# A change to a kernel

A Trainium2 kernel in raw Bass. Each change is traced through the code before it is run; then its result is given, and at the end why.

## The inputs

From the reference program:

~~~python
D_MODEL = 1024
BATCH = 1
SEQ = 512
DEPTH = 1
SB_HEADS = 8
SB_HEAD_DIM = 64
SB_WIDTH = SB_HEADS * SB_HEAD_DIM
MLA_HEADS = 8
MLA_NOPE_DIM = 64
MLA_ROPE_DIM = 32
MLA_V_DIM = 64
MLA_Q_RANK = 384
MLA_KV_RANK = 256
MLA_WIDTH = MLA_HEADS * MLA_V_DIM
MLA_QK_DIM = MLA_NOPE_DIM + MLA_ROPE_DIM
Q_BLOCK = 128
ROPE_BASE = 10000.0
EPS = 1e-6
SPLITS = (SB_WIDTH, SB_WIDTH, SB_WIDTH, SB_WIDTH,
          MLA_Q_RANK, MLA_KV_RANK, MLA_ROPE_DIM, MLA_WIDTH,
          D_MODEL, D_MODEL)
IN_WIDTH = int(sum(SPLITS))
SPLIT_POINTS = tuple(int(v) for v in np.cumsum(SPLITS)[:-1])
PLE_DIM = 256
MIX_WIDTH = D_MODEL
GDN_WIDTH = D_MODEL // 2
GDN_HEAD_DIM = 128
GDN_HEADS = GDN_WIDTH // GDN_HEAD_DIM
FOX_WIDTH = MIX_WIDTH - GDN_WIDTH
FOX_HEAD_DIM = 64
FOX_HEADS = FOX_WIDTH // FOX_HEAD_DIM
CONV_WIDTH = 4
CHUNK = 64
D_FF = -(-8 * D_MODEL // (3 * 256)) * 256
IN_SIZES = [3 * GDN_WIDTH, GDN_WIDTH, GDN_HEADS, GDN_HEADS, 3 * FOX_WIDTH, FOX_HEADS]
def setup_inputs(seed=0):
    out = dict(first_inputs(seed))
    for name, value in second_inputs(seed + 1).items():
        if name != "x":
            out[name + "_2"] = value
    return out
def setup_inputs(seed=0):
    import zlib
    import numpy as np
    out = dict(_drawn_inputs(seed))
    spreads = {}
    factors = {'b_ada': 7.882,
     'norm_gain': 8.0,
     'q_norm_gain': 8.0,
     'w_uq': 5.191,
     'kv_norm_gain': 8.0,
     'ple_norm_w_2': 3.625}
    for name, (base, spread) in spreads.items():
        noise = np.random.default_rng([zlib.crc32(name.encode()), seed]).standard_normal(out[name].shape)
        drawn = base * np.exp(spread * noise) if base else spread * noise
        out[name] = __import__('jax').numpy.asarray(drawn.astype(out[name].dtype))
    for name, factor in factors.items():
        out[name] = (out[name] * factor).astype(out[name].dtype)
    return out
~~~

## The kernel

This version passes the check below. Parts that the changes do not touch are left out, as marked.

~~~python
import math
from contextlib import ExitStack
import concourse.bass as bass
import numpy as np
from concourse import mybir
F32 = mybir.dt.float32
F32R = mybir.dt.float32r
I32 = mybir.dt.int32
BF16 = mybir.dt.bfloat16
ALU = mybir.AluOpType
ACT = mybir.ActivationFunctionType
AX = mybir.AxisListType
S = 512
# ... lines 14 to 17 left out
FFB = 22
EXPLN = "natural_log_exp_and_others"
SILU = "silu_and_others"
O_IDENT, O_NIDENT, O_ONES, O_NONES, O_TRI, O_COL = 0, 128, 256, 384, 512, 640
# ... lines 22 to 31 left out
RIGHT = {1: 0, 5: 1, 7: 2, 2: 3, 3: 4, 4: 5, 6: 6}
QUARTER = 128 * 4 * 128
RUN = FFB * QUARTER // 128
# ... lines 35 to 54 left out
PRODUCTS = products()
AT = {k: i for i, k in enumerate(PRODUCTS)}
# ... lines 57 to 77 left out
    def __init__(self, sem, keys, step=1):
        self.sem = sem
# ... lines 80 to 84 left out
        self.sem, self.n = sem, 0
# ... lines 86 to 91 left out
    def wait_ge(self, sem, value):
        if self.met.get(id(sem), 0) < value:
            self.met[id(sem)] = value
            self.eng.wait_ge(sem, value)
# ... lines 96 to 114 left out
HALVES = (0, 1)
# ... lines 116 to 157 left out
def build(nc, w_all, cst_d, rc_d, gc_d, rm_d, vec_d, x_d, xn_d, c_d, pos_d, ada_d, p_d, ln_d, out_d):
# ... lines 159 to 170 left out
    with top:
        def sem(n):
            return top.enter_context(nc.semaphore(n))
        def sig(n, keys=(0,), step=1):
            return Sig(sem(n), keys, step)
        def sb(stack, name, shape, dt=F32):
            return stack.enter_context(nc.sbuf_tensor(name, shape, dt))
        PB = [top.enter_context(nc.psum_tensor(f"pb{i}", [128, 512], F32)) for i in range(8)]
# ... lines 179 to 191 left out
        sq = sb(top, "sq", [128, 2, S])
        ssq = sb(top, "ssq", [128, S])
        rsb = sb(top, "rsb", [128, S])
        tmpf = sb(top, "tmpf", [128, 2, S])
        ple = nc.dram_tensor("ple_scratch", (8, 128, S), F32, kind="Internal").ap()
        sums = nc.dram_tensor("w_sums", (4, 128 * RUN), F32, kind="Internal").ap()
# ... lines 198 to 208 left out
        junk2 = rsb[:, :].bitcast(BF16)
# ... lines 210 to 236 left out
        with ExitStack() as s5:
            mhi = sb(s5, "mhi", [128, NB, S], F32R)
            mlo = sb(s5, "mlo", [128, NB, S], F32R)
            ssq2 = sb(s5, "ssq2", [128, S])
# ... lines 241 to 276 left out
        NM, X = fk, fv
        with ExitStack() as hs:
            hlo3 = sb(hs, "hlo3", [128, NB, S], F32R)
        k2.close()
        with ExitStack() as fw:
            xq4 = sb(fw, "xq4", [128, 4, 3, 256])
            sb(fw, "pad5", [128, 26112])
            xqs = sb(fw, "xqs", [128, 2, 6, 256])
# ... lines 285 to 292 stand in the diff
        with ExitStack() as fd:
            hhi4 = sb(fd, "hhi4", [128, NB, S], F32R)
            hlo4 = sb(fd, "hlo4", [128, NB, S], F32R)
            opBh, opBl, opCh, opCl = (sb(fd, n, [128, FK, 256], F32R) for n in ("opBh", "opBl", "opCh", "opCl"))
            xt0, xt1, xt2 = (sb(fd, f"xt{t_}", [128, D]) for t_ in range(3))
        with ExitStack() as fs:
            sb(fs, "pad8", [128, 43, 256])
# ... lines 300 to 316 left out
        nat = rsb[:, :].rearrange("p (a b) -> p a b", a=4)
        fP5, fPT5 = (x[:, :, :].rearrange("p a b -> p (a b)").rearrange("p (a b) -> p a b", b=S) for x in (fP, fPT))
        l2sq = [sq[:, 0, :], sq[:, 1, :], cbt2[:, 0, :], cbt2[:, 1, :]] + [fP5[:, k, :] for k in range(4)]
        l2rt = [tmpf[:, 0, :], tmpf[:, 1, :]] + [fPT5[:, k, :] for k in range(5)] + [fP5[:, 4, :]]
        EG = [fP5[:, h, :] for h in range(4)]
        SD = [sq[:, 0, :], sq[:, 1, :], cbt2[:, 0, :], cbt2[:, 1, :]]
        KD = [tmpf[:, 0, :], tmpf[:, 1, :], fPT5[:, 0, :], fPT5[:, 1, :]]
# ... lines 324 to 326 left out
        pp_, sg_ = tmpf, ssq
        squares = [ssq[:, :]] + [x[:, i, :] for x, i in ((sq, 0), (sq, 1), (sq, 0), (sq, 1), (tmpf, 0), (tmpf, 1), (sq, 0))]
        U, W = X, NM
# ... lines 330 to 334 left out
        p5d, hg = sq, sq
        dump = [x[:, :].bitcast(BF16)[:, 512 * k:512 * k + 512] for x in (ssq, rsb) for k in range(2)]
        s5 = (bcst[:, :, :].rearrange("p a b -> p (a b)").bitcast(F32), cst[:, O_NONES:O_NONES + 256])
# ... lines 338 to 363 left out
        def weights_of(name, idx):
# ... lines 365 to 367 left out
            hi, lo = (x.rearrange("p (k n) -> p k n", k=kb) for x in split_at(w, kb * n))
            return hi, lo, w
# ... lines 370 to 384 left out
        def quarter(kind, q, u):
            at = QOFF + (q * FFB + u) * QUARTER
            src = sums[q, u * QUARTER:(u + 1) * QUARTER] if kind == "sum" else w_all[at:at + QUARTER]
# ... lines 388 to 410 left out
        def inverse(pr, p0=0, p1=128):
            return X[p0:p1, pr, :].rearrange("p (a b) -> p a b", a=8)
        def turned(pr, p0=0, p1=128):
            return X[p0:p1, 2 + pr, :].rearrange("p (a b) -> p a b", a=8)
# ... lines 415 to 434 left out
        PROD = sig("pe_prod", PRODUCTS)
# ... lines 436 to 448 left out
        RSQ = sig("act_rsqrt", [(k, s_) for k in ("x", "cq", "kv", "r1", "n12", *range(8), "ffn", "ple2", "ple0", "fin2", "fin0", "fin1")
                                for s_ in ("ln", "exp")])
# ... lines 451 to 459 left out
        NRM = sig("pe_nrm", ("cq", "kv", "r1", "n12", *range(8), "ffn", "columns", *(("x", i) for i in range(8)),
# ... lines 461 to 480 left out
        TXR = sig("dve_txr", [(r, m) for r in "ow" for m in range(8)])
        G12, ALX, ROW1, LG1, LG2, ROW2 = (
            sig(n) for n in ("dve_g12", "act_al", "dve_row1", "dve_lg1", "act_lg2", "dve_row2"))
        FQK, TX1B, ROWT = sig("dve_fqk", range(8)), sig("dve_tx1b", range(8)), sig("pe_rowt")
        NAT, COL1, COLS, FV = sig("dve_nat"), sig("dve_col1"), sig("act_cols"), sig("act_fv", (0, 1))
        CZERO, CVE, GQ = sig("pool_czero"), sig("dve_cve", range(12)), sig("dve_gq", range(12))
        FV2, CBM, CB = sig("dve_fv2", (3, 2)), sig("pe_cb", range(8)), sig("cb_read", range(8))
        GQS, GZ, GZS = sig("act_gqs", range(12)), sig("dve_gz", range(4)), sig("act_gzs", range(4))
# ... lines 489 to 506 stand in the diff
        OPH, OPL = sig("act_op", PARTS), sig("dve_op", PARTS)
        H4H, H4L = sig("act_h4", range(8)), sig("dve_h4", range(8))
        PGT, FIN = sig("act_pgt", range(len(UNITS))), sig("dve_fin", ("first", (2, 0), (2, 1), (3, 0), (3, 1), "gain0", "gain1", 0, (1, 1)))
        DTAIL = sig("dve_tail", [(k, i) for i in range(len(UNITS)) for k in ("m", "x")])
        ROOTS = [(2, "sums"), (0, "sums"), (2, "sum"), (3, "sum"), (0, "sum"), (1, "all")]
        RF = sig("dve_rf", ROOTS)
# ... lines 513 to 523 left out
        def used(w):
            name, idx = PLAN[w][:2]
            if name == "st":
                return PROD(PRODUCTS[2 * idx + 1])
# ... lines 528 to 532 left out
        def sync_program(e):
            S_ = Queue(e)
            loaded = [0]
            def load(upto):
                while loaded[0] < min(upto, len(PLAN)):
                    i = loaded[0]
                    if i == len(PLAN) - 1:
                        S_.wait_ge(*FV_(("late", 1)))
# ... lines 541 to 601 left out
        def pool_program(e):
# ... lines 603 to 617 left out
            for step_ in (2048.0, 1.0):
                G.wait_ge(*GPS.tick())
                e.tensor_scalar(rn[:, :], ang[:, :], 1 / (2 * math.pi * step_), 12582912.0, ALU.mult, ALU.add
# ... lines 621 to 623 left out
                for pt in parts:
# ... lines 625 to 627 left out
                    e.tensor_tensor(ang[:, :], ang[:, :], rk[:, :], ALU.add).then_inc(GPS.sem, 1)
# ... lines 629 to 633 left out
            e.tensor_tensor(krs[64:96, :], tmpf[64:96, 0, :], tmpf[64:96, 1, :], ALU.add).then_inc(ROPED.sem, 1)
            done = [0]
            def sum_step(out, src, add, run=RUN):
                for c in range(0, run, 2048):
# ... lines 638 to 641 left out
                    if add:
                        e.dma_start(o, i, accum_op=ALU.add).then_inc(SUMS[n % 3].sem, 16)
# ... lines 644 to 657 left out
            G.wait_ge(*RSQ(("n12", "exp")))
# ... lines 659 to 689 left out
        def tensor_program(e):
            T = Queue(e)
            free = [[] for _ in range(8)]
            def mm(out, lhs, rhs, start, stop):
                return e.matmul(out, lhs, rhs, start=start, stop=stop, skip_group_check=True)
# ... lines 695 to 697 left out
            def mm3(out, lh, ll, rh, rl, start, stop):
                mm(out, lh, rl, start, False)
                mm(out, ll, rh, False, False)
                return mm(out, lh, rh, False, stop)
            def project(name, idx, m, b, act, q=0, n0=0, k0=0, start=True, stop=True, mark=None):
                hi, lo, w = weights_of(name, idx)
# ... lines 704 to 708 left out
                for k in range(kn):
                    T.wait_ge(*LO(key(k0 + k)))
# ... lines 711 to 715 left out
            def project_group(chs, act, order=range(8), split=True, between=None, alone=0):
                ah, al, key = act
                order = list(order)
                def high(name, idx, m, b, k):
                    hi, lo, w = weights_of(name, idx)
# ... lines 721 to 729 left out
                def low(name, idx, m, b, k):
                    hi, lo, w = weights_of(name, idx)
# ... lines 732 to 751 left out
            def project_nat(name, banks, act, between=None):
                ah, al, key = act
                for c in range(4):
                    if c == 2 and between is not None:
                        between()
                    hi, lo, w = weights_of(name, c)
# ... lines 758 to 789 left out
            for m in range(8):
                f, t_ = m // 4, m % 4
                hi, lo, w = weights_of("pp", f)
# ... lines 793 to 904 left out
            hi, lo, w = weights_of("uv", 0)
# ... lines 906 to 1185 left out
            for pr in PAIRS:
                T.wait_ge(*VD(("x", 5, pr)))
                bank(4 * pr)
                for j in range(8):
                    t = mm(PB[4 * pr][64:128, 64 * j:64 * j + 64], beside(NM, pr)[:, j, :], inverse(pr, 0, 64)[:, j, :], True, True)
# ... lines 1191 to 1193 left out
            for pr in PAIRS:
# ... lines 1195 to 1197 left out
                for j in range(8):
                    t = mm(PB[4 * pr + 2][0:64, 64 * j:64 * j + 64], prod(pr, 64, 128)[:, j, :], diag(Y, pr, 1)[:, j, :], True, True)
                t.then_inc(PD.sem, 1)
                free[4 * pr + 2] = [AD(("y", 6, pr))]
            def inv_u(t_):
                b = GB["u", t_]
                bank(b)
                for h in range(4):
                    t = mm(PB[b][:, 128 * h:128 * h + 128], hh(Y, h, t_), hh(VBN, h, t_), True, True)
# ... lines 1207 to 1216 left out
            def chunk_state(c):
                bank(2 + c % 2)
                for h in range(4):
                    t = mm(PB[2 + c % 2][:, 128 * h:128 * h + 128], hh(KDEC, h, c), news(c)[:, 128 * h:128 * h + 128],
# ... lines 1221 to 1223 left out
            def chunk_out(c):
                for h in range(4):
                    t = mm(PB[4 + c % 2][:, 128 * h:128 * h + 128], hh(QKT, h, c), news(c)[:, 128 * h:128 * h + 128],
# ... lines 1227 to 1247 left out
            for c in range(1, 4):
# ... lines 1249 to 1251 left out
                for h in range(4):
                    t = mm(PB[c % 2][:, 128 * h:128 * h + 128], hh(W, h, c), st2[:, c % 2, 128 * h:128 * h + 128], True, True)
# ... lines 1254 to 1256 left out
                for h in range(4):
                    mm(PB[4 + c % 2][:, 128 * h:128 * h + 128], hh(gq, h, c), st2[:, c % 2, 128 * h:128 * h + 128], h == 0, False)
# ... lines 1259 to 1268 left out
            for m in range(8):
                if m > 3:
                    project("wo2", m, 128, m, oact)
                free[m] = [TXR(("w", m))]
            def product(p_, u):
                hi, lo, w = weights_of("st", AT[p_, u] // 2)
                k0, x = 4 * (AT[p_, u] % 2), RIGHT[p_]
                b = FF_BANK[p_] + 4 * (u % 2)
                T.wait_ge(*WLO(w))
                if p_ in (1, 5):
                    bank(b)
                elif p_ in (6, 2):
# ... lines 1281 to 1300 stand in the diff
                    t = mm(PB[6][:, t_:t_ + 1], rsb[:, 128 * t_:128 * t_ + 128], ident[:, 0:1], True, True)
                t.then_inc(NRM.sem, 1)
                free[6] = [FV_(("columns", 0))]
            def turn_in(i):
                t_, f = BLOCKS[i]
                bank(TURN_BANK[i % 2])
                for k in range(4):
                    t = e.transpose(PB[TURN_BANK[i % 2]][:, 128 * k:128 * k + 128], hh(xT, 4 * f + k, t_), ident)
                t.then_inc(NRM.sem, 1)
                free[TURN_BANK[i % 2]] = [FA(("x_in", i))]
            def turn_back(i):
                b = BACK_BANK[i % 4]
                bank(b)
                T.wait_ge(*FV_(("x_d", i)))
# ... lines 1315 to 1318 left out
            for s_, (p_, j) in enumerate(DOWN):
                n = DOWN_P.index(p_)
                hi, lo, w = weights_of("dn", s_ // 2)
# ... lines 1322 to 1329 left out
                if j == 0:
                    if p_ == 6:
                        T.wait_ge(*FA(("seed_d", 1)))
                    if p_ in (7, 3):
                        T.wait_ge(*FV_(("third", 1)))
                    if p_ == 4:
                        T.wait_ge(*FV_(("late", 1)))
                for tb in range(2):
# ... lines 1338 to 1341 left out
                    t = mm3(PB[b][:, :], oph[n % 3][:, j, c], opl[n % 3][:, j, c], hi[:, s_ % 2, :], lo[:, s_ % 2, :],
                            j == 0 and p_ in (1, 5), j == FK - 1)
                t.then_inc(DONE.sem, 1)
                if (p_, j) == (5, FK - 1):
                    free[2], free[6] = [FA(("p5_d", 0))], [FA(("p5_d", 1))]
                if (p_, j) == (2, FK - 1):
                    free[0], free[4] = [FV_(("x_d", 0))], [FV_(("x_d", 1))]
            for b, i in ((3, 4), (7, 5), (1, 6), (5, 7)):
                free[b] = [FV_(("x_d", i))]
            for i, (f, t_, c0, wd) in enumerate(UNITS):
# ... lines 1352 to 1355 left out
                for j in range(4):
                    hi, lo, w = weights_of("pg", 4 * f + j)
                    T.wait_ge(*WLO(w))
                    for q in range(2):
                        k = 2 * j + q
                        T.wait_ge(*H4L(max(BLOCKS.index((t_, x)) for x in range(k // 4 + 1))))
                        t = mm3(PB[b][:, 0:wd], hh(hhi4, k, t_), hh(hlo4, k, t_), hi[:, q, c0:c0 + wd], lo[:, q, c0:c0 + wd],
# ... lines 1363 to 1367 left out
        def scalar_program(e):
            A = Queue(e)
            split_to = [0]
            def copy(out, in_, **kw):
                return e.activation(out, in_, ACT.Copy, **kw)
            def conv(name, idx=0, look=LOOK):
                while split_to[0] < min(PIDX[name, idx] + 1 + look, len(PLAN)):
# ... lines 1375 to 1380 left out
                    hi = split_at(w, n)[0]
                    if PLAN[i][0] == "pg":
                        for q in range(2):
                            c, k = slice(512 * q, 512 * q + 512), 2 * (PLAN[i][1] % 4) + q
                            t = copy(hi[:, c], raw_of(i)[:, c], scale=vc(V_PN + k))
                        t.then_inc(WHI.sem, 1)
                    else:
                        copy(hi, raw[:, i % NRAW, 0:n]).then_inc(WHI.sem, 1)
            def root(dst, b, n, key, bias=eps_c, scale=0.0):
                A.wait_ge(*NRM(key))
                e.activation(dst, PB[b][:, :], ACT.Ln, bias=bias, scale=1.0 / n).then_inc(RSQ.sem, 1)
                A.wait_ge(*RSQ((key, "ln")))
                e.activation(dst, dst, ACT.Exp, scale=-0.5, bias=scale).then_inc(RSQ.sem, 1)
# ... lines 1394 to 1397 left out
            def x_square(t_):
                A.wait_ge(*XIN[t_]())
                e.activation((sq, tmpf)[t_ // 2][:, :, :].rearrange("p a b -> p (a b)"), xn[:, t_, :], ACT.Square,
                             accum_out=rsx[:, t_:t_ + 1]).then_inc(XSQ.sem, 1)
            def modulated(b):
# ... lines 1403 to 1406 left out
                for out, sem_ in ((hhi[:, b, :], HI1.sem), (tmpf[:, b % 2, :], HI.sem)):
# ... lines 1408 to 1413 left out
            for m in range(8):
# ... lines 1415 to 1421 left out
                if m == 5:
# ... lines 1423 to 1425 left out
                    e.activation(rsx[:, :], rsx[:, :], ACT.Ln, bias=eps_c, scale=1.0 / D).then_inc(RSQ.sem, 1)
                    A.wait_ge(*RSQ(("x", "ln")))
                    e.activation(rsx[:, :], rsx[:, :], ACT.Exp, scale=-0.5).then_inc(RSQ.sem, 1)
# ... lines 1429 to 1530 left out
            def rotary_rows(r):
                A.wait_ge(*KCB(("sum", r)))
                for i in range(4):
                    copy(qc[64:96, 4 * r + i, :], (sq, tmpf)[r][32 * i:32 * i + 32, 1, :]).then_inc(QC.sem, 1)
# ... lines 1535 to 1633 left out
            for m in range(8):
                if m > 1:
                    conv("wo", m)
                A.wait_ge(*TXR(("o", m)))
# ... lines 1638 to 1641 left out
                e.activation(sq[:, 1, :] if m else ssq[:, :], xT[:, m, :], ACT.Square).then_inc(SQ.sem, 1)
                if m > 1:
                    A.wait_ge(*SS(("o", 2 * m - 1)))
                e.activation(sq[:, 0, :] if m else ssq2[:, :], xT[:, m, :], ACT.Square, scale=vc(V_N1 + m)
                             ).then_inc(SQ.sem, 1)
            conv("small")
            root(rsb[:, :], 6, D, "r1")
# ... lines 1649 to 1740 left out
            for t_ in range(4):
                A.wait_ge(*PD(("ro", t_)))
                for h in range(4):
                    c = slice(128 * h, 128 * h + 128)
                    t = e.activation(sq[:, t_ % 2, c], PB[4 + t_ % 2][:, c], ACT.Square, accum_out=rso[:, t_, h:h + 1])
# ... lines 1746 to 1753 left out
            def scaled(m):
                A.wait_ge(*TXR(("w", m)))
                if m > 5:
                    A.wait_ge(*LO(("w", m - 2)))
                copy(xq4[:, m, 0:3:2, :] if m < 4 else xqs[:, m % 2, 0:2, :], xT[:, m, :].rearrange("p (a b) -> p a b", a=2),
                     scale=vc(V_FN + m)).then_inc(FA.sem, 1)
            def square_in(m):
                A.wait_ge(*TXR(("w", m)))
# ... lines 1762 to 1764 left out
            def combined_high(m):
                A.wait_ge(*FV_(("x", m)))
                if m < 4:
                    copy(xhi[:, m, 0:2, :], xq4[:, m, 0:2, :]).then_inc(HI.sem, 1)
                else:
                    copy(xhi[:, m - 4, 2:7, :], xqs[:, m % 2, 1:6, :]).then_inc(HI.sem, 1)
            for m in range(7):
                conv("wo2", 0, m + 4)
                scaled(m)
                square_in(m)
                combined_high(m)
            scaled(7)
            square_in(7)
            def seed(u):
# ... lines 1779 to 1789 stand in the diff
            def act_high(u):
                A.wait_ge(*FV_(("a", u)))
                copy(opAh[:, u, :], act_of(u, 0, 1, 256)[:, 0, :], scale=-1.0).then_inc(HI.sem, 1)
            def conv_for(p_, u):
                conv("st", AT[p_, u] // 2)
# ... lines 1795 to 1806 stand in the diff
            act_high(0)
            for u in range(2, FFB):
# ... lines 1809 to 1818 stand in the diff
            silu(FFB - 1)
            def part_high(n, i):
                if n in SUMMED:
                    A.wait_ge(*L2N((n, i)))
                    src = part(ops, n, i)
                else:
                    A.wait_ge(*FV_(("sums", FFB - 1)))
                    A.wait_ge(*(PROD(PRODUCTS[-1]) if n == 2 else DONE((DOWN_P[n - 3], FK - 1))))
                    src = side({2: "AD", 4: "D", 5: "DB", 6: "CD"}[n], i)
                copy(part(oph, n, i), src).then_inc(OPH.sem, 1)
            def down_seed(tb):
                A.wait_ge(*DONE((1, FK - 1)))
                A.wait_ge(*FV_(("a", FFB - 1)))
                copy(PB[DOWN_BANK[6][tb]][:, :], PB[DOWN_BANK[1][tb]][:, :]).then_inc(FA.sem, 1)
            def down_fifth(tb):
                A.wait_ge(*DONE((5, FK - 1)))
                copy(p5d[:, tb, :], PB[DOWN_BANK[5][tb]][:, :]).then_inc(FA.sem, 1)
            def turned_in(i):
                A.wait_ge(*NRM(("x", i)))
                copy(half_of(i), PB[TURN_BANK[i % 2]][:, :]).then_inc(FA.sem, 1)
            def square_of(i):
                t_, f = BLOCKS[i]
                A.wait_ge(*FV_(("x_d", i)))
                e.activation(dump[i % 4], half_of(i), ACT.Square, scale=1 / 16, accum_out=psq[:, f, t_:t_ + 1]).then_inc(FA.sem, 1)
# ... lines 1843 to 1846 left out
            def gate_root(t0):
                c = slice(t0, t0 + 2)
                A.wait_ge(*RF((t0, "sums")))
                e.activation(rp[:, c], rp[:, c], ACT.Ln, bias=eps4_c).then_inc(RSQ.sem, 1)
                A.wait_ge(*RSQ((f"ple{t0}", "ln")))
                e.activation(rp[:, c], rp[:, c], ACT.Exp, scale=-0.5).then_inc(RSQ.sem, 1)
# ... lines 1853 to 1875 left out
            def gate(i):
                f, t_, c0, wd = UNITS[i]
                A.wait_ge(*PGU(i))
                A.wait_ge(*RSQ((f"ple{t_ - t_ % 2}", "exp")))
                if i > 1:
                    A.wait_ge(*DTAIL(("x", i - 2)))
                e.activation(tmpf[:, i % 2, 0:wd], PB[UNIT_BANK[i]][:, 0:wd], ACT.Tanh, scale=rp[:, t_:t_ + 1]).then_inc(PGT.sem, 1)
# ... lines 1883 to 1892 left out
            def final_root(key, c):
                e.activation(rf[:, c], rf[:, c], ACT.Ln, bias=eps_c).then_inc(RSQ.sem, 1)
                A.wait_ge(*RSQ((key, "ln")))
                e.activation(rf[:, c], rf[:, c], ACT.Exp, scale=-0.5).then_inc(RSQ.sem, 1)
# ... lines 1897 to 1917 left out
            A.wait_ge(*RSQ(("fin1", "exp")))
# ... lines 1919 to 1922 left out
        def vector_program(e):
            V = Queue(e)
            split_to = [0]
            def tt(out, a, b, op):
                return e.tensor_tensor(out, a, b, op)
            def stt(out, a, s, b, op0, op1):
                return e.scalar_tensor_tensor(out, a, s, b, op0, op1)
            def ada(n):
# ... lines 1931 to 1935 left out
                e.tensor_tensor_reduce(out=junk[:, :], in0=ada_slot(n), in1=cbt[:, :], scale=vc(V_NG + at - 8) if 8 <= at < 16 else 1.0,
                                       scalar=mod0[:, at:at + 1],
                                       op0=ALU.mult, op1=ALU.add, accum_out=mod[:, at:at + 1]).then_inc(ADA.sem, 1)
            def x_square(t_):
                V.wait_ge(*XIN[t_]())
                e.tensor_tensor_reduce(out=junk2[:, :], in0=xn[:, t_, :], in1=xn[:, t_, :], scale=1.0, scalar=0.0,
                                       op0=ALU.mult, op1=ALU.add, accum_out=rsx[:, t_:t_ + 1]).then_inc(XSD.sem, 1)
            def conv(name, idx=0, look=LOOK):
                while split_to[0] < min(PIDX[name, idx] + 1 + look, len(PLAN)):
# ... lines 1945 to 1948 left out
                    hi, lo = split_at(w, n)
                    if PLAN[i][0] == "pg":
                        for q in range(2):
                            c, k = slice(512 * q, 512 * q + 512), 2 * (PLAN[i][1] % 4) + q
                            t = stt(lo[:, c], raw_of(i)[:, c], vc(V_PN + k), fr(hi[:, c]), ALU.mult, ALU.subtract)
                        t.then_inc(WLO.sem, 1)
                    else:
                        tt(lo, raw[:, i % NRAW, 0:n], fr(hi), ALU.subtract).then_inc(WLO.sem, 1)
            def low(key, out, src, hi):
                V.wait_ge(*HI(key))
                tt(out, src, fr(hi), ALU.subtract).then_inc(LO.sem, 1)
            def sum_in(r, k, src, dst):
                V.wait_ge(*SQ((r, k)))
                tt(dst, dst, src, ALU.add).then_inc(SS.sem, 1)
# ... lines 1963 to 1975 left out
            stt(mod0[:, 8:16], mod0[:, 8:16], one_c, vec[:, V_NG:V_NG + 8], ALU.add, ALU.mult).then_inc(DVS.sem, 1)
            V.wait_ge(*DVS.tick())
            for n in range(16):
                ada(n)
                if n == 1:
# ... lines 1981 to 1986 left out
                    V.wait_ge(*RSQ(("x", "exp")))
# ... lines 1988 to 2033 left out
            def latent_normed(key, lo_, n_, g_):
                V.wait_ge(*RSQ((key, "exp")))
                for m in range(n_):
                    k = lo_ + m
                    V.wait_ge(*SQ(("c", k)))
                    stt(gbt[:, k, :], gbt[:, k, :], vc(g_ + m), rsb[:, :], ALU.mult, ALU.mult).then_inc(CQN.sem, 1)
# ... lines 2040 to 2125 left out
            for r in range(2):
# ... lines 2127 to 2130 left out
                tt(buf[:, 1, :], buf[:, 1, :], buf[:, 0, :], ALU.add).then_inc(KCB.sem, 1)
# ... lines 2132 to 2185 left out
            def filler_b():
# ... lines 2187 to 2194 left out
                for m in range(8):
                    V.wait_ge(*proj("wa", m // 2, m % 2))
                    V.wait_ge(*TGA(m))
                    stt(gax[:, m, :], gax[:, m, :], 1.0, PB[WA_BANK[m]][:, :], ALU.add, ALU.mult).then_inc(WAE.sem, 1)
# ... lines 2199 to 2238 left out
            for m in range(9):
                if m < 8:
                    V.wait_ge(*proj("wb", m // 2, m % 2))
                    V.wait_ge(*TGB(m))
                    stt(gbt[:, m, :], gbt[:, m, :], 1.0, PB[m % 4][:, :], ALU.add, ALU.mult).then_inc(WBE.sem, 1)
                    V.wait_ge(*WBE(m))
                    tt(gbt[:, m, :], gbt[:, m, :], gax[:, m, :], ALU.add).then_inc(MG.sem, 1)
# ... lines 2246 to 2253 left out
            for m in range(8):
# ... lines 2255 to 2258 left out
                stt(xT[:, m, :], PB[4 + m if m < 2 else (m - 2) % 4][:, :], mod[:, 16 + m:17 + m], xT[:, m, :], ALU.mult,
                    ALU.add).then_inc(TXR.sem, 1)
# ... lines 2261 to 2269 left out
            stt(ssq2[:, :], ssq[:, :], EPS, ssq2[:, :], ALU.mult, ALU.add).then_inc(SS.sem, 1)
            rs2 = ssq[:, :]
            conv("small")
            tt(pr_[:, 0:1], vc(V_DT, 0, 96), vc(V_FB, 0, 96), ALU.add).then_inc(DVS.sem, 1)
# ... lines 2274 to 2277 left out
            V.wait_ge(*RSQ(("n12", "exp")))
            tt(rowt[0:96, :], PB[3][0:96, :], rs2[0:96, :], ALU.mult).then_inc(DVS.sem, 1)
            V.wait_ge(*DVS.tick())
            e.tensor_scalar(rowt[0:96, :], rowt[0:96, :], pr_[:, 0:1], s1c, ALU.add, ALU.mult).then_inc(ROW1.sem, 1)
            V.wait_ge(*ROW1())
            e.tensor_scalar(lg[:, :], rowt[0:96, :], 40.0, None, ALU.min).then_inc(LG1.sem, 1)
            for m in range(8):
# ... lines 2285 to 2287 left out
                if m < 4:
                    stt(fqo[:, m, :], PB[m if m < 3 else 7][:, :], 0.125, rs2, ALU.mult, ALU.mult).then_inc(FQK.sem, 1)
                else:
                    tt(fk[:, m - 4, :], PB[m][:, :], rs2, ALU.mult).then_inc(FQK.sem, 1)
                if m == 4:
# ... lines 2293 to 2298 left out
                    e.tensor_tensor_scan(rowt[0:96, :], rmk[:, :], lg[:, :], 0.0, ALU.mult, ALU.add).then_inc(DVS.sem, 1)
# ... lines 2300 to 2302 left out
                    c3 = rowt[0:4, :].rearrange("p (c j) -> p c j", j=128)
# ... lines 2304 to 2307 left out
                if m > 3:
                    V.wait_ge(*RSQ(("r1", "exp")))
                    for k in (2 * m - 8, 2 * m - 7):
                        stt(xT[:, k, :], xT[:, k, :], vc(V_N1 + k), rsb[:, :], ALU.mult, ALU.mult).then_inc(TX1B.sem, 1)
# ... lines 2312 to 2317 left out
            tt(cols[:, 1, :, :], nat[:, :, 0:4], nat[:, :, 32:36], ALU.add).then_inc(COL1.sem, 1)
            V.wait_ge(*HI(("n", 0)))
            stt(nlo[:, :, :], nat[:, :, 0:4], -1.0, fr(nhi[:, :, :]), ALU.mult, ALU.subtract).then_inc(LO.sem, 1)
# ... lines 2321 to 2359 left out
            for m in range(4):
# ... lines 2361 to 2363 left out
                for k in ((), (0, 1, 2, 3), (4, 5, 6, 7), ())[m]:
                    V.wait_ge(*RSQ((k, "exp")))
# ... lines 2366 to 2419 left out
            def turn_32(lv, pr):
                V.wait_ge(*VD(("x", lv, pr)))
                e.transpose(X[:, 2 + pr, :], X[:, pr, :]).then_inc(VD.sem, 1)
# ... lines 2423 to 2444 left out
            def gated(t_):
# ... lines 2446 to 2448 left out
                stt(gzs[:, :, c], v3(PB[6 + t_ % 2][:, :]), vc(V_GN), gzs[:, :, c], ALU.mult, ALU.mult).then_inc(VD.sem, 1)
# ... lines 2450 to 2457 left out
            for c in range(1, 4):
# ... lines 2459 to 2463 left out
                if c < 3:
# ... lines 2465 to 2467 left out
                    tt(st2[:, (c + 1) % 2, :], sg_[:, :], PB[2 + c % 2][:, :], ALU.add).then_inc(VD.sem, 1)
# ... lines 2469 to 2479 left out
            def residual(r, m, b):
                tt(xT[:, m, :], xT[:, m, :], PB[b][:, :], ALU.add).then_inc(TXR.sem, 1)
# ... lines 2482 to 2485 left out
            for m in range(8):
# ... lines 2487 to 2489 left out
                if m < 4:
                    V.wait_ge(*FA(("x", m)))
                    tt(x[:, m, 1, :], x[:, m, 0, :], x[:, m, 2, :], ALU.add).then_inc(FV_.sem, 1)
# ... lines 2493 to 2495 left out
                    low(("w", m), xlo[:, m, 0:2, :], x[:, m, 0:2, :], xhi[:, m, 0:2, :])
                else:
                    V.wait_ge(*TXR(("w", m)))
                    if m > 5:
                        V.wait_ge(*LO(("w", m - 2)))
                    stt(y[:, 2:4, :], xT[:, m, :].rearrange("p (a b) -> p a b", a=2), vc(V_FN + m), x[:, k, 0:3:2, :],
                        ALU.mult, ALU.subtract)
                    V.wait_ge(*FA(("x", m)))
                    stt(y[:, 4, :], y[:, 0, :], -1.0, y[:, 1, :], ALU.mult, ALU.subtract)
                    stt(y[:, 5, :], x[:, k, 0, :], -1.0, y[:, 1, :], ALU.mult, ALU.subtract).then_inc(FV_.sem, 1)
                    if m < 7:
                        conv("wo2", 0, m + 4)
                    else:
                        square_sum(4)
                        square_sum(5)
# ... lines 2511 to 2547 stand in the diff
                    stt(opAl[:, u, :], act_of(u, 0, 1, 256)[:, 0, :], -1.0, fr(opAh[:, u, :]), ALU.mult, ALU.subtract
                        ).then_inc(LO.sem, 1)
                    return
                V.wait_ge(*FV_(("a", u)))
                k_, d_ = act_of(u - FK)[:, 0, :], act_of(u, 256, 1, 256)[:, 0, :]
                c_ = act_of(u, 0, 1, 256)[:, 0, :]
                tt(k_[:, 256:512], d_, k_[:, 256:512], ALU.subtract)
                tt(k_[:, 0:256], k_[:, 0:256], d_, ALU.subtract)
                tt(c_, c_, d_, ALU.subtract).then_inc(FV_.sem, 1)
# ... lines 2557 to 2571 left out
            for u in range(2, FFB):
# ... lines 2573 to 2580 left out
                if u < FFB - 1:
# ... lines 2582 to 2584 left out
            gate_early(FFB - 1)
            up_late(FFB - 1)
            conv_for(2, FFB - 1)
            gate_late(FFB - 1)
            conv("st", len(PRODUCTS) // 2 - 1)
            gated_up(FFB - 1)
            act_low(FFB - 1)
            def part_sum(n, i):
                if i == 0:
                    V.wait_ge(*FV_(("sums", FFB - 1)))
                    V.wait_ge(*(PROD(PRODUCTS[-1]) if n == 1 else DONE((DOWN_P[0], FK - 1))))
                if n == 1:
                    t = stt(part(ops, n, i), side("DB", i), -1.0, side("AD", i), ALU.mult, ALU.subtract)
# ... lines 2598 to 2603 left out
            def root_columns():
                V.wait_ge(*NRM("columns"))
                e.tensor_copy(rsc[:, 0:4], PB[6][:, 0:4]).then_inc(FV_.sem, 1)
                V.wait_ge(*FV_(("columns", 0)))
                e.tensor_scalar(rsc[:, 4:8], rsc[:, 0:4], -1.0, None, ALU.mult).then_inc(FV_.sem, 1)
            def down_third(tb):
                V.wait_ge(*DONE((6, FK - 1)))
                V.wait_ge(*FA(("p5_d", tb)))
                V.wait_ge(*FV_(("columns", 1)))
                tt(PB[DOWN_BANK[3][tb]][:, :], PB[DOWN_BANK[6][tb]][:, :], p5d[:, tb, :], ALU.add).then_inc(FV_.sem, 1)
            def down_late(tb):
                V.wait_ge(*DONE((7, FK - 1)))
                tt(tmpf[:, tb, :], PB[DOWN_BANK[7][tb]][:, :], p5d[:, tb, :], ALU.add).then_inc(FV_.sem, 1)
            def add_down(i):
                t_, f = BLOCKS[i]
                V.wait_ge(*FA(("x_in", i)))
                if i in (2, 3):
                    V.wait_ge(*FV_(("late", i - 2)))
                    src = tmpf[:, i - 2, :]
# ... lines 2623 to 2627 left out
                stt(half_of(i), src, rsc[:, r:r + 1], half_of(i), ALU.mult, ALU.add).then_inc(FV_.sem, 1)
# ... lines 2629 to 2631 left out
            def gate_root(t0):
                V.wait_ge(*FA(("sq_d", {2: 5, 0: 7}[t0])))
                c = slice(t0, t0 + 2)
                tt(rp[:, c], psq[:, 0, c], psq[:, 1, c], ALU.add).then_inc(RF.sem, 1)
# ... lines 2636 to 2671 left out
            def gate_out(i):
                f, t_, c0, wd = UNITS[i]
                s_, x_ = tmpf[:, i % 2, 0:wd], xt[t_][:, 512 * f + c0:512 * f + c0 + wd]
                V.wait_ge(*PLIN())
                V.wait_ge(*PGT(i))
                stt(s_, s_, 1.0, plr[:, 4 * f + t_, c0:c0 + wd], ALU.add, ALU.mult).then_inc(DTAIL.sem, 1)
                V.wait_ge(*DTAIL(("m", i)))
                tt(x_, x_, s_, ALU.add).then_inc(DTAIL.sem, 1)
            def squares_sum(i):
                f, t_, c0, wd = UNITS[i]
                V.wait_ge(*SQ(("f", i)))
                tt(rf[:, t_:t_ + 1], fsq[:, 0, t_:t_ + 1], fsq[:, 1, t_:t_ + 1], ALU.add).then_inc(RF.sem, 1)
# ... lines 2684 to 2687 left out
            def final_out(t_, f):
                c = slice(512 * f, 512 * f + 512)
                V.wait_ge(*LNIN())
                stt(outT[:, t_, c], xt[t_][:, c], rf[:, t_:t_ + 1], lnr[:, c], ALU.mult, ALU.mult).then_inc(FIN.sem, 1)
            for i in range(len(UNITS)):
# ... lines 2693 to 2701 left out
                if i == 5:
                    V.wait_ge(*RSQ(("fin2", "exp")))
# ... lines 2704 to 2712 left out
            e.tensor_tensor_reduce(out=dump[0][:, 0:512], in0=xt1[:, 512:1024], in1=xt1[:, 512:1024], scale=1 / 1024,
                                   scalar=fsq[:, 0, 1:2], op0=ALU.mult, op1=ALU.add, accum_out=rf[:, 1:2]).then_inc(RF.sem, 1)
            V.wait_ge(*RSQ(("fin0", "exp")))
            V.wait_ge(*FIN("gain1"))
            e.tensor_scalar(outT[:, 0, :], outT[:, 0, :], rf[:, 0:1], None, ALU.mult).then_inc(FIN.sem, 1)
            V.wait_ge(*RSQ(("fin1", "exp")))
# ... lines 2719 to 2752 left out
def blocks_of(w, cols, k0=0, kb=None):
# ... lines 2754 to 2808 left out
        for k0 in (0, 4):
# ... lines 2810 to 2857 left out
~~~

## The check

Each version is built for the chip and then run in the instruction-level simulator with its race detector on. The run must end, and the outputs must be finite and agree with the reference within bounds. A version can fail by a data race, a semaphore race, a deadlock, NaN or inf, wrong values, a read of memory that it has not written, or a refusal by the build. The simulator fills memory that was never written with NaN and refuses most reads of bytes that still belong to an earlier tile.

## Change 1, to the kernel above

~~~diff
--- before.py
+++ after.py
@@ -285,8 +285,8 @@
         with ExitStack() as ff:
             aF0 = sb(ff, "aF0", [128, 15, S])
             sb(ff, "pad7", [128, S])
-            xhi = sb(ff, "xhi", [128, 4, 7, 256], F32R)
-            xlo = sb(ff, "xlo", [128, 4, 7, 256], F32R)
+            xhl = sb(ff, "xhl", [128, 2, 4, 7, 256], F32R)
+            xhi, xlo = (xhl[:, i, :, :, :] for i in HALVES)
             aF1 = sb(ff, "aF1", [128, 7, S])
             opAh, opAl = (sb(ff, n, [128, FK, 256], F32R) for n in ("opAh", "opAl"))
             xt3 = sb(ff, "xt3", [128, D])
@@ -489,18 +489,26 @@
         L2S, L2N = sig("dve_l2s", range(8)), sig("dve_l2n", [*range(8), *((n, i) for n, i in PARTS if n in SUMMED)])
         YI, YJ, RG = sig("pool_y", range(3)), sig("dve_y"), sig("pool_rg", (1, 2))
         PD, AD, VD = (sig(n, keys) for n, keys in zip(("pe_delta", "act_delta", "dve_delta"), delta_order()))
-        ACT_FF = [("x", m) for m in range(8)] + [(k, u) for u in (0, 1) for k in ("seed", "p5")] + [("silu", 0)]
+        ACT_FF = [("x", m) for m in range(8)] + [("seed", 0), ("seed", 1), ("c3", 0), ("c3", 1), ("silu", 0)]
         DVE_FF = [("x", m) for m in range(8)]
-        DVE_FF += [("c12", 0), ("c22", 0), ("c12", 1), ("g", 0, 0), ("g", 0, 1), ("g", 1, 0), ("a", 0)]
+        def early(u):
+            return [("sum0", u), ("g", u, 0)]
+        def late(u):
+            return [("sum1", u), ("g", u, 1)]
+        def third(u):
+            return [("p5", u), ("c12", u)]
+        def up(u):
+            return [("sum2", u), ("c22", u)]
+        DVE_FF += third(0) + up(0) + third(1) + early(0) + late(0) + early(1) + [("sum3", 0), ("a", 0)]
         for u in range(2, FFB):
-            ACT_FF += [("seed", u), ("p5", u), ("silu", u - 1)]
-            DVE_FF += [("c22", u - 1), ("g", u - 1, 1), ("c12", u), ("a", u - 1)]
-            DVE_FF += [("g", u, 0)] if u < FFB - 1 else []
+            ACT_FF += [("seed", u), ("silu", u - 1), ("c3", u)]
+            DVE_FF += up(u - 1) + late(u - 1) + third(u) + [("sum3", u - 1), ("a", u - 1)]
+            DVE_FF += early(u) if u < FFB - 1 else []
             DVE_FF += [("sums", u - 1)] if u - 1 >= FK else []
-            DVE_FF += [("g", u, 0)] if u == FFB - 1 else []
+            DVE_FF += early(u) if u == FFB - 1 else []
         ACT_FF += [("silu", FFB - 1)] + [(k, b) for k in ("seed_d", "p5_d") for b in (0, 1)]
         ACT_FF += [("x_in", i) for i in range(8)] + [("sq_d", i) for i in range(8)]
-        DVE_FF += [("c22", FFB - 1), ("g", FFB - 1, 1), ("a", FFB - 1), ("sums", FFB - 1), ("columns", 0), ("columns", 1)]
+        DVE_FF += up(FFB - 1) + late(FFB - 1) + [("sum3", FFB - 1), ("a", FFB - 1), ("sums", FFB - 1), ("columns", 0), ("columns", 1)]
         DVE_FF += [("third", 0), ("third", 1), ("x_d", 0), ("x_d", 1), ("late", 0), ("late", 1)] + [("x_d", i) for i in range(2, 8)]
         FA, FV_ = sig("act_ff", ACT_FF), sig("dve_ff", DVE_FF)
         DONE, PGU = sig("pe_down", DOWN), sig("pe_pg", range(len(UNITS)))
@@ -1281,20 +1289,22 @@
                     T.wait_ge(*FA(("seed", u)))
                 else:
                     T.wait_ge(*FV_((("c22" if p_ == 4 else "c12"), u)))
+                    T.wait_ge(*FA(("c3", u)))
                 for k in range(4):
                     T.wait_ge(*LO(("w", k if x < 2 else k + 4)))
-                    t = mm3(PB[b][:, 0:256], hi[:, k0 + k, :], lo[:, k0 + k, :], xhi[:, k, x, :], xlo[:, k, x, :],
-                            k == 0 and p_ in (1, 5), k == 3)
+                    mm(PB[b][:, :].rearrange("p (a n) -> p a n", a=2), hi[:, k0 + k, :], xhl[:, :, k, x, :],
+                       k == 0 and p_ in (1, 5), False)
+                    t = mm(PB[b][:, 0:256], lo[:, k0 + k, :], xhi[:, k, x, :], False, k == 3)
                 t.then_inc(PROD.sem, 1)
                 if p_ in (1, 5):
-                    free[b] = [FV_(("g", u, 0)) if p_ == 1 else FA(("p5", u))]
+                    free[b] = [FV_(("g", u, 0)) if p_ == 1 else FV_(("p5", u))]
             for p_, u in PRODUCTS:
                 product(p_, u)
                 if (p_, u) == (7, 0):
                     T.wait_ge(*SS(("w", 7)))
                     sum_squares(7, "ffn", ssq[:, :])
             for b, u in ((0, FFB - 2), (4, FFB - 1)):
-                free[b], free[b + 2] = [FV_(("g", u, 0))], [FA(("p5", u))]
+                free[b], free[b + 2] = [FV_(("g", u, 0))], [FV_(("p5", u))]
             def columns_of_root():
                 bank(6)
                 for t_ in range(4):
@@ -1779,11 +1789,14 @@
                 a, b = 4 * (u % 2), 4 * (u % 2) + 1
                 A.wait_ge(*PROD((1, u)))
                 A.wait_ge(*(FV_(("a", u - 2)) if u > 1 else TXR(("w", b))))
-                copy(PB[b][:, 0:256], PB[a][:, 0:256]).then_inc(FA.sem, 1)
-            def fifth(u):
-                A.wait_ge(*PROD((5, u)))
-                A.wait_ge(*(FV_(("c22", u - 2)) if u > 1 else TXR(("w", 7))))
-                copy(s5[u % 2], PB[2 + 4 * (u % 2)][:, 0:256]).then_inc(FA.sem, 1)
+                copy(PB[b][:, :], PB[a][:, :]).then_inc(FA.sem, 1)
+            def third_rest(u):
+                b = 4 * (u % 2) + 3
+                A.wait_ge(*PROD((6, u)))
+                A.wait_ge(*(FV_(("g", u - 2, 1)) if u > 1 else TXR(("w", b))))
+                if u == 1:
+                    A.wait_ge(*RSQ(("ffn", "ln")))
+                copy(PB[b][:, 256:512], PB[b - 2][:, 256:512]).then_inc(FA.sem, 1)
             def silu(u):
                 A.wait_ge(*FV_(("g", u, 1)))
                 e.activation(tmpf[:, u % 2, :], tmpf[:, u % 2, :], ACT.Silu).then_inc(FA.sem, 1)
@@ -1795,12 +1808,12 @@
             seed(0)
             combined_high(7)
             conv("st", 0, LOOK + 1)
-            fifth(0)
             seed(1)
-            fifth(1)
             conv_for(7, 0)
+            third_rest(0)
             root(rsb[:, :], 7, D, "ffn")
             e.preload_act_table_set(SILU)
+            third_rest(1)
             conv_for(3, 0)
             silu(0)
             conv_for(4, 0)
@@ -1809,10 +1822,10 @@
                 conv_for(1, u)
                 seed(u)
                 conv_for(5, u)
-                fifth(u)
                 conv_for(3, u - 1)
                 silu(u - 1)
                 conv_for(4, u - 1)
+                third_rest(u)
                 if u - 1 < FK:
                     act_high(u - 1)
             conv("st", len(PRODUCTS) // 2 - 1)
@@ -2511,37 +2524,54 @@
                     low(("w", m), xlo[:, k, 2:7, :], y[:, 1:6, :], xhi[:, k, 2:7, :])
             conv("st", 0, LOOK + 1)
             square_sum(6)
+            def folded(out, b):
+                return e.tensor_reduce(out, PB[b][:, :].rearrange("p (a n) -> p n a", a=2), AX.X, ALU.add)
             def third_seed(u):
                 g = 4 * (u % 2)
+                V.wait_ge(*PROD((5, u)))
+                if u < 2:
+                    V.wait_ge(*TXR(("w", 7)))
+                folded(s5[u % 2], g + 2).then_inc(FV_.sem, 1)
+                V.wait_ge(*FV_(("p5", u)))
                 V.wait_ge(*PROD((6, u)))
-                V.wait_ge(*FA(("p5", u)))
                 if u > 1:
                     V.wait_ge(*FV_(("g", u - 2, 1)))
                 else:
                     V.wait_ge(*TXR(("w", g + 3)))
                     if u:
                         V.wait_ge(*RSQ(("ffn", "ln")))
+                V.wait_ge(*FA(("c3", u)))
                 tt(PB[g + 3][:, 0:256], PB[g + 1][:, 0:256], s5[u % 2], ALU.add).then_inc(FV_.sem, 1)
             def up_late(u):
+                b, x_ = 4 * (u % 2) + 1, sq[:, u % 2, 256:512]
                 V.wait_ge(*PROD((7, u)))
                 V.wait_ge(*(FV_(("a", u - 2)) if u > 1 else SS(("w", 7))))
-                tt(sq[:, u % 2, 256:512], PB[4 * (u % 2) + 1][:, 0:256], s5[u % 2], ALU.add).then_inc(FV_.sem, 1)
+                tt(x_, PB[b][:, 0:256], s5[u % 2], ALU.add).then_inc(FV_.sem, 1)
+                V.wait_ge(*FV_(("sum2", u)))
+                tt(x_, x_, PB[b][:, 256:512], ALU.add).then_inc(FV_.sem, 1)
             def gate_early(u):
+                b, x_ = 4 * (u % 2), tmpf[:, u % 2, 0:256]
                 V.wait_ge(*PROD((2, u)))
                 V.wait_ge(*RSQ(("ffn", "exp")))
-                tt(tmpf[:, u % 2, 0:256], PB[4 * (u % 2)][:, 0:256], rsb[:, 0:256], ALU.mult).then_inc(FV_.sem, 1)
+                folded(x_, b).then_inc(FV_.sem, 1)
+                V.wait_ge(*FV_(("sum0", u)))
+                tt(x_, x_, rsb[:, 0:256], ALU.mult).then_inc(FV_.sem, 1)
             def gate_late(u):
+                b, x_ = 4 * (u % 2) + 3, tmpf[:, u % 2, 256:512]
                 V.wait_ge(*PROD((3, u)))
-                stt(tmpf[:, u % 2, 256:512], PB[4 * (u % 2) + 3][:, 0:256], -1.0, rsb[:, 256:512], ALU.mult, ALU.mult
-                    ).then_inc(FV_.sem, 1)
+                folded(x_, b).then_inc(FV_.sem, 1)
+                V.wait_ge(*FV_(("sum1", u)))
+                stt(x_, x_, -1.0, rsb[:, 256:512], ALU.mult, ALU.mult).then_inc(FV_.sem, 1)
             def gated_up(u):
-                s_ = tmpf[:, u % 2, :]
-                V.wait_ge(*FA(("silu", u)))
+                s_, b, x_ = tmpf[:, u % 2, :], 4 * (u % 2) + 1, sq[:, u % 2, 0:256]
                 V.wait_ge(*FV_(("c22", u)))
                 a_ = act_of(u)[:, 0, :]
+                V.wait_ge(*PROD((4, u)))
+                folded(x_, b).then_inc(FV_.sem, 1)
+                V.wait_ge(*FA(("silu", u)))
                 tt(a_[:, 256:512], s_[:, 256:512], sq[:, u % 2, 256:512], ALU.mult)
-                V.wait_ge(*PROD((4, u)))
-                tt(a_[:, 0:256], PB[4 * (u % 2) + 1][:, 0:256], s_[:, 0:256], ALU.mult).then_inc(FV_.sem, 1)
+                V.wait_ge(*FV_(("sum3", u)))
+                tt(a_[:, 0:256], x_, s_[:, 0:256], ALU.mult).then_inc(FV_.sem, 1)
             def act_low(u):
                 if u < FK:
                     V.wait_ge(*HI(("a", u)))
~~~

### Trace

1. Hunks in diff order.
   - Allocation: `xhi` and `xlo` become views of `xhl` [128,2,4,7,256] F32R.
   - Key lists: `ACT_FF` drops `p5` and gains `c3`. `DVE_FF` gains `p5`, `sum0` to `sum3`.
   - `product`: two matmuls per k replace three. The first writes all 512 columns of PSUM bank b. There is an added wait on `c3`, and `free` for banks 2 and 6 names the DVE semaphore.
   - ACT: `seed` copies 512 columns, `fifth` goes, `third_rest` arrives, and the calls move.
   - DVE: `folded` sums bank halves into `s5`, `tmpf` or `sq`, with extra waits.

2. Allocation. Two tensors of 4·7·256·4 = 28672 bytes per partition become one of 57344, in the same place between `pad7` and `aF1`, so `aF1` and later tensors do not move. The generator over `HALVES = (0, 1)` yields hi then lo. Printed uses such as `xhi[:, m, 0:2, :]` and `xlo[:, k, 2:7, :]` index four remaining dims and stay valid.

3. The wide matmul. The moving operand `xhl[:, :, k, x, :]` is [128,2,256], 512 columns, with an outer step of 7168 elements, which fits 16 bits. The output is 512 fp32 = 2048 bytes, exactly one bank. Partitions come from dim 0. This is legal.

4. Arithmetic. Left columns collect hi·xhi plus lo·xhi; right columns collect hi·xlo. Their sum equals the three terms of `mm3`. For p 1 and 5, `start` at k=0 clears the bank and writes all 512 columns; the second matmul has start False and adds to the left half.

5. Do the right halves of banks 1, 3, 5, 7 accumulate on ACT-written data? The Trainium skill's PSUM page says a matmul without first_mm adds only where the bit is set, and ACT and DVE leave the bits alone. Earlier writers are full-width: `residual` adds `PB[b][:, :]` into `xT` for wo2, and the "ffn" root reads `PB[7][:, :]`. Both need matmul output in all 512 columns, so the bits are set. Products 6, 7, 4 and 3 never use start.

6. Values through the chain for one u, g = 4·(u%2).
   - Bank g holds P1, then P1+P2; `gate_early` folds it.
   - Bank g+1 gets P1 in both halves from `seed`, then P6.
   - Bank g+3 left = bank g+1 left + folded P5. Bank g+3 right = bank g+1 right, by `third_rest`. Their sum plus P3 is the third result.
   - `up_late` after P7 adds left + s5, then right, giving P1+P6+P7+P5.
   - P4 adds to bank g+1, and `gated_up` folds it.

   Every part is counted once.

7. Can P7 overwrite bank g+1 before both readers finish? P7 waits for `c12` and `c3`. P4 waits for `c22`, which is now the second `up_late` add, after the right half was read. P3 waits for `c12` and `c3`, so bank g+3 is fully seeded.

8. Bank conflicts between ACT and DVE. `third_rest(u)` reads g+1 and writes g+3. DVE waits `FA(("c3", u))` before its add on the same banks. Before that wait DVE folds bank g+2, a different bank. For u=1, bank 7 is also read by the "ffn" root; `RSQ(("ffn", "ln"))` is waited on both engines. For u=2, ACT waits `g(0,1)`, the second op of `gate_late(0)`, so the fold of bank 3 is over.

9. Reuse of banks. `seed(2)` writes all of bank 1 after `("a", 0)`, which follows `sum3`, the last read of bank 1. Product (1,2) waits `g(0,0)`, after `sum0` on bank 0. Product (5,2) waits `FV_(("p5", 0))`, the fold itself.

10. DVE counts. Start: p5, c12, sum2, c22 for 0; p5, c12 for 1; sum0, g00, sum1, g01, sum0, g10, sum3, a0. This is the old c12, c22, c12, g, g, g, a order with pairs substituted. The calls in 2557 to 2571 are left out, but the diff does not alter them. For middle u=10: up(9), late(9), third(10), sum3, a(9), early(10). For u = 21, `sums` 20 precedes early(21), then up, late, sum3, a, sums as the printed tail calls run. Inside each function the increments follow the list.

11. ACT counts. Calls: seed(0), seed(1), third_rest(0), third_rest(1), silu(0); the loop has seed(u), silu(u-1), third_rest(u); then silu(21). The list matches.

12. SBUF ordering. `s5[u%2]` was written by ACT behind `c22(u-2)`; now DVE writes it, and `up_late(u-2)` read it on DVE. Waits on later `FV_` counts lie between. For u below 2 the wait on `TXR(("w", 7))` remains. The new scratch `sq[:, u%2, 0:256]` held squares; `up_late` waits `SS(("w", 7))` for u<2 and `a(u-2)` afterwards. `down_fifth` writes `p5d` = `sq` only after `down_seed` waited for `a(21)`. The folds into `tmpf` stand behind the waits of the former writes, and each read-back has a `sum` wait.

13. New operands. `folded` reads one PSUM tensor as [128,256,2], reduces the innermost axis and writes fp32 to SBUF. DVE may read PSUM, and the precision stays fp32. `third_rest` reads and writes PSUM in fp32 on ACT, which is allowed.

14. Deadlock. In the steady state `third_rest(u)` waits P6(u) and `g(u-2,1)`. `silu(u-1)` before it waits `g(u-1,1)`, which DVE issues before `third_seed(u)`. DVE then waits for `c3(u)`, and no ring forms. At the start, P7(0) waits for `c3(0)`, behind `seed(1)` on ACT; that needs P1(1) before P7(0) in `PRODUCTS`. `third_rest(1)` needs the weights of P6(1) split before `conv_for(3, 0)`. The order and `LOOK` are left out. The old `seed(1)` and `fifth(1)` before `conv_for(7, 0)` agree with the first requirement. DVE running `third_seed(1)` before `gate_late(0)` agrees with P6(1) being early, though it does not prove the second.

15. Forecast. No printed line gives a fault. The riskiest new access is ACT writing the right half of bank g+3 while DVE seeds the left; `V.wait_ge(*FA(("c3", u)))` closes it. What remains is a hang at the unseen product order. A pass is expected.

Verdict before the run: it passes the check (chance of passing: 80 in 100).

### Result

The version passed the check.

## Why change 1 passed

A near version failed with a data race:

~~~text
PsumBankConflict: PSUM bank conflict (core 0): DVE READ(pb1) and the earlier Activation READ(pb1) both use PSUM bank 1, partitions 0-31, and nothing orders them: the earlier instruction is Activation instruction #531 and engine DVE is only synchronized with Activation instructions through #527.
Prior Instruction I-2018 : ACT Activation wait:S[pe_prod]>=5 out=[dt.float32@pb3_set+256:[[512, 128], [1, 256]]] in=[dt.float32@pb1_set+256:[[512, 128], [1, 256]], 0, 1, 0] func=ActivationFunctionType.Copy  update:S[act_ff]++1
[cut]
~~~

From that version to this one:

~~~diff
--- before.py
+++ after.py
@@ -2541,4 +2541,5 @@
                     if u:
                         V.wait_ge(*RSQ(("ffn", "ln")))
+                V.wait_ge(*FA(("c3", u)))
                 tt(PB[g + 3][:, 0:256], PB[g + 1][:, 0:256], s5[u % 2], ALU.add).then_inc(FV_.sem, 1)
             def up_late(u):
~~~

`third_seed` used to be the only seeder of bank g+3. Now two engines seed it. ACT's `third_rest` runs `copy(PB[b][:, 256:512], PB[b - 2][:, 256:512])`, and DVE runs `tt(PB[g + 3][:, 0:256], PB[g + 1][:, 0:256], s5[u % 2], ALU.add)`. The columns are disjoint, but both read bank g+1 and write bank g+3. Both start after `PROD((6, u))`, which does not order them with each other. `V.wait_ge(*FA(("c3", u)))` does: DVE starts only after the copy has completed.

The near version differs by that line alone. Its message names an ACT Copy from `pb1_set+256` to `pb3_set+256` behind `pe_prod>=5`. That is `third_rest(0)`, as b = 3. The other side is a DVE read of pb1, with DVE synchronized only through ACT instruction #527 while the copy is #531. The DVE instruction is not printed in full; it is likely the `tt` of `third_seed(0)`.

The message states the checker's rule: two engines using one bank on the same partitions must be ordered, even for two reads. The Trainium skill's PSUM page says the same of the chip, per bank and 32-partition quadrant, disjoint columns included. Later users are ordered too: products 7, 4 and 3 wait for `("c3", u)` and for `c12` or `c22`.

The trace in hindsight. The forecast was right. Step 8 decided it: it paired `third_rest` with DVE's add on banks g+1 and g+3 and closed the pair with `FA(("c3", u))`, the line whose removal caused the near version's failure. Recounted: 4·7·256 = 7168 elements and 28672 bytes per view, 2·256 = 512 columns and 2048 bytes, and both key lists against the printed calls. The call order of step 10 rests partly on left-out lines, and step 14 on the unseen `PRODUCTS` and `LOOK`. The pass settles step 14's doubt about a hang in the simulator. The message's `pe_prod>=5` makes P6(0) the fifth product, which leaves room for P1(1) before it. Step 5's claim about written-bits is settled for the simulator only; a chip run was not run.

To carry over. When a change splits the seeding of a PSUM bank between ACT and DVE, look for a wait that orders the two instructions on every shared bank, source as well as destination. Disjoint columns, two reads, or a common wait on the producing matmul do not order them.
